# A change to a kernel

A Trainium2 kernel in Tile. Each change is traced through the code before it is run; then its result is given, and at the end why.

## The inputs

From the reference program:

~~~python
D_MODEL = 2048
BATCH = 1
SEQ = 256
DEPTH = 2
N_META = 16
N_MIXERS = 2
N_RWKV = (DEPTH + 1) // 2
N_GLA = DEPTH // 2
D_FF = 4 * D_MODEL
NORM_EPS = 1e-6
RW_HEAD = 64
RW_HEADS = D_MODEL // RW_HEAD
RW_DECAY_LORA = 96
RW_AAA_LORA = 96
RW_MV_LORA = 64
RW_GATE_LORA = 256
RW_GN_EPS = 64e-5
GLA_HEADS = 4
GLA_DK = D_MODEL // 2
GLA_DV = D_MODEL
GLA_HK = GLA_DK // GLA_HEADS
GLA_HV = GLA_DV // GLA_HEADS
GLA_GATE_LORA = 16
GLA_TAU = 16.0
GLA_CHUNK = 64
GLA_HEAD_EPS = 1e-5
GLA_IN = 2 * GLA_DK + 2 * GLA_DV + GLA_GATE_LORA
kernel_name = 'meta_rwkv7_gla_sqrelu_hybrid'
_drawn_inputs = setup_inputs
def setup_inputs(seed: int = 0) -> dict:
    key = jax.random.key(seed)
    ks = iter(jax.random.split(key, 48))
    f32 = jnp.float32
    D = D_MODEL
    def nrm(shape, scale):
        return jax.random.normal(next(ks), shape, f32) * scale
    def unif(shape, lo, hi):
        return jax.random.uniform(next(ks), shape, f32, lo, hi)
    return {
        'x': nrm((BATCH, SEQ, D), 1.0),
        'meta': nrm((N_META, D), 1.0),
        'norm_mix': 1.0 + nrm((DEPTH, D), 0.05),
        'norm_mlp': 1.0 + nrm((DEPTH, D), 0.05),
        'norm_f': 1.0 + nrm((D,), 0.05),
        'mlp_w1': nrm((DEPTH, D, D_FF), D ** -0.5),
        'mlp_w2': nrm((DEPTH, D_FF, D), D_FF ** -0.5),
        'rw_mix': unif((N_RWKV, 6, D), 0.0, 1.0),
        'rw_w_rkv': nrm((N_RWKV, 3, D, D), D ** -0.5),
        'rw_w0': unif((N_RWKV, D), -6.0, -0.5),
        'rw_w1': nrm((N_RWKV, D, RW_DECAY_LORA), D ** -0.5),
        'rw_w2': nrm((N_RWKV, RW_DECAY_LORA, D), 0.5 * RW_DECAY_LORA ** -0.5),
        'rw_a0': nrm((N_RWKV, D), 0.1),
        'rw_a1': nrm((N_RWKV, D, RW_AAA_LORA), D ** -0.5),
        'rw_a2': nrm((N_RWKV, RW_AAA_LORA, D), RW_AAA_LORA ** -0.5),
        'rw_v0': nrm((N_RWKV - 1, D), 0.1),
        'rw_v1': nrm((N_RWKV - 1, D, RW_MV_LORA), D ** -0.5),
        'rw_v2': nrm((N_RWKV - 1, RW_MV_LORA, D), RW_MV_LORA ** -0.5),
        'rw_g1': nrm((N_RWKV, D, RW_GATE_LORA), D ** -0.5),
        'rw_g2': nrm((N_RWKV, RW_GATE_LORA, D), RW_GATE_LORA ** -0.5),
        'rw_k_k': 0.85 + nrm((N_RWKV, D), 0.05),
        'rw_k_a': 1.0 + nrm((N_RWKV, D), 0.05),
        'rw_r_k': nrm((N_RWKV, RW_HEADS, RW_HEAD), 0.1),
        'rw_ln_w': 1.0 + nrm((N_RWKV, D), 0.05),
        'rw_ln_b': nrm((N_RWKV, D), 0.01),
        'rw_w_o': nrm((N_RWKV, D, D), D ** -0.5),
        'gla_w_in': nrm((N_GLA, D, GLA_IN), D ** -0.5),
        'gla_w_a2': nrm((N_GLA, GLA_GATE_LORA, GLA_DK), GLA_GATE_LORA ** -0.5),
        'gla_b_a': nrm((N_GLA, GLA_DK), 0.1),
        'gla_gn_w': 1.0 + nrm((N_GLA, GLA_DV), 0.05),
        'gla_w_o': nrm((N_GLA, GLA_DV, D), GLA_DV ** -0.5),
    }
def setup_inputs(seed=0):
    import zlib
    import numpy as np
    out = dict(_drawn_inputs(seed))
    spreads = {}
    factors = {'rw_w1': 3.741, 'rw_w2': 3.787, 'rw_ln_b': 8.0, 'gla_b_a': 3.003, 'gla_gn_w': 3.212}
    for name, (base, spread) in spreads.items():
        noise = np.random.default_rng([zlib.crc32(name.encode()), seed]).standard_normal(out[name].shape)
        drawn = base * np.exp(spread * noise) if base else spread * noise
        out[name] = __import__('jax').numpy.asarray(drawn.astype(out[name].dtype))
    for name, factor in factors.items():
        out[name] = (out[name] * factor).astype(out[name].dtype)
    return out
~~~

## The kernel

This version passes the check below. Parts that the changes do not touch are left out, as marked.

~~~python
from contextlib import ExitStack
import numpy as np
import concourse.bass as bass
import concourse.tile as tile
from concourse import mybir
from concourse._compat import with_exitstack
F32 = mybir.dt.float32
F32R = mybir.dt.float32r
AF = mybir.ActivationFunctionType
ALU = mybir.AluOpType
AX = mybir.AxisListType
PSUM = bass.MemoryType.PSUM
DRAM = bass.MemoryType.DRAM
P = 128
D = 2048
KT = D // P
NMETA = 16
SEQ = 256
T = NMETA + SEQ
TQ = 320
FF = 4 * D
NHB = FF // D
HEAD = 64
NG = 4
C = 64
NC4 = 4
DECAY = float(np.exp(-0.5))
NORM_EPS = 1e-6
GN_EPS = 64e-5
HK = 256
HV = 512
GH = 4
TAU = 16.0
HEAD_EPS = 1e-5
VEC = ["norm_mix0", "norm_mix1", "norm_mlp0", "norm_mlp1", "norm_f", "mix0", "mix1", "mix2", "mix3",
       "mix4", "mix5", "w0", "a0", "k_k", "k_a", "r_k", "ln_w", "ln_b", "gn_w"]
VI = {n: i for i, n in enumerate(VEC)}
class Kern:
    def __init__(self, ctx, tc, ap):
        self.ctx, self.tc, self.nc, self.ap = ctx, tc, tc.nc, ap
        self.cp = ctx.enter_context(tc.tile_pool(name="cp", bufs=1))
        self.wp = ctx.enter_context(tc.tile_pool(name="wp", bufs=1))
        self.ps = ctx.enter_context(tc.tile_pool(name="ps", bufs=1, space=PSUM))
        self.dp = ctx.enter_context(tc.tile_pool(name="dp", bufs=1, space=DRAM))
        self.uid = 0
        self.hp = ctx.enter_context(tc.tile_pool(name="hp", bufs=1))
        self.xp = ctx.enter_context(tc.tile_pool(name="xp", bufs=1))
        self.hres = self.t(self.hp, [P, KT, T], "hres")
        self.raw_bufs, self.hi_bufs = 3, 2
        self.split_parts = 1
    def nm(self, s):
        self.uid += 1
        return f"{s}_{self.uid}"
    def t(self, pool, shape, tag, bufs=1, dt=F32):
        return pool.tile(shape, dt, tag=tag, bufs=bufs, name=self.nm(tag))
    def xs(self, pool):
        if pool is not self.xp:
            return [self.t(pool, [P, 2, T], "x", KT, F32R) for _ in range(KT)]
        pairs = [self.t(pool, [P, 4, T], "x", KT // 2, F32R) for _ in range(KT // 2)]
        return [p[:, 2 * i : 2 * i + 2] for p in pairs for i in range(2)]
    def pt(self, tag, bufs):
        return self.ps.tile([P, 512], F32, tag=tag, bufs=bufs, name=self.nm(tag))
    def pj(self):
        return self.pt("pj", 2)
    def pm(self):
        return self.pt("pm", 1)
    def ptr(self):
        return self.pt("pt", 2)
    def pry(self):
        return self.pt("pry", 1)
    def pu(self):
        return self.pt("pu", 2)
    def vec(self, name, j):
        c = VI[name] * KT + j
        return self.vecs[:, c : c + 1]
    def consts(self):
# ... lines 77 to 80 left out
        self.bones = self.cst[:, 128:256]
# ... lines 82 to 96 left out
        for e in (NORM_EPS, GN_EPS, HEAD_EPS):
            x = self.t(self.cp, [P, 1], f"eps{len(self.eps)}")
            nc.vector.memset(x, e)
            self.eps[e] = x
    def wload(self, src, prio=2000):
        nc = self.nc
        with self.tc.high_priority(offset=prio) if prio else ExitStack():
# ... lines 104 to 113 left out
        return hi, lo
    def mm3(self, out, hi, lo, ws, xh, xl, first, last):
        nc = self.nc
        nc.tensor.matmul(out, hi[:, ws], xh, start=first, stop=False)
        nc.tensor.matmul(out, hi[:, ws], xl, start=False, stop=False)
        nc.tensor.matmul(out, lo[:, ws], xh, start=False, stop=last)
    def proj(self, srcs, x, n, off=0, bank=None):
        ps = bank() if bank else self.pj()
        nk = 8 * len(srcs)
        for i, s in enumerate(srcs):
            hi, lo = self.wload(s)
            for j in range(8):
                kt = 8 * i + j
                xt = x[kt]
                self.mm3(ps[:, :n], hi, lo, slice(j * P, (j + 1) * P), xt[:, 0, off : off + n],
                         xt[:, 1, off : off + n], kt == 0, kt == nk - 1)
        return ps[:, :n]
# ... lines 131 to 143 left out
    def joined(self, pool, halves):
        nc = self.nc
        a, b = halves
        c = self.t(pool, [P, SEQ], "cj", 2)
        nc.scalar.copy(c, b)
        nc.vector.tensor_tensor(out=c, in0=a, in1=c, op=ALU.add)
        return c
    def addto(self, h, halves):
        for a in halves:
            self.nc.vector.tensor_tensor(out=h, in0=a, in1=h, op=ALU.add)
    def proj32(self, srcs, x, n):
        nc = self.nc
        ps = self.pj()
        for i, s in enumerate(srcs):
            with self.tc.high_priority(offset=2000):
                raw = self.t(self.wp, [P, 1024], "raw", self.raw_bufs)
                nc.sync.dma_start(raw, s)
            for j in range(8):
                kt = 8 * i + j
                nc.tensor.matmul(ps[:, :n], raw[:, j * P : (j + 1) * P], x(kt), start=kt == 0, stop=kt == 8 * len(srcs) - 1)
        return ps[:, :n]
    def rstd_from(self, pool, ss, n, scale, eps, tag, bufs=1):
        nc = self.nc
        r = self.t(pool, [P, n], tag, bufs)
        nc.scalar.activation(r, ss, AF.Ln, scale=scale, bias=self.eps[eps])
        nc.scalar.activation(r, r, AF.Exp, scale=-0.5)
        return r
    def prep(self, tmp, kt, h, gname, xt, acc, n):
        nc = self.nc
        g = self.vec(gname, kt)
        nc.scalar.mul(xt[:, 0, :n], h, g)
        nc.vector.scalar_tensor_tensor(out=xt[:, 1, :n], in0=h, scalar=g, in1=xt[:, 0, :n].bitcast(F32),
                                       op0=ALU.mult, op1=ALU.subtract)
        self.sqacc(tmp, kt, h, acc, n)
    def sqacc(self, tmp, kt, h, acc, n, bufs=1):
        nc = self.nc
        if kt == 0:
            nc.scalar.activation(acc[:, :n], h, AF.Square)
        else:
            sq = self.t(tmp, [P, T], "sq", bufs)
            nc.scalar.activation(sq[:, :n], h, AF.Square)
            nc.vector.tensor_tensor(out=acc[:, :n], in0=acc[:, :n], in1=sq[:, :n], op=ALU.add)
    def accstd(self, pool, acc, n, tag="acc", bufs=1):
        ss = self.pm()
        self.nc.tensor.matmul(ss[:, :n], self.ones, acc[:, :n], start=True, stop=True)
        return self.rstd_from(pool, ss[:, :n], n, 1.0 / D, NORM_EPS, tag, bufs)
    def mlp(self, layer, x, rstd, hres, off, done):
# ... lines 191 to 193 left out
        with ExitStack() as es:
            hp = es.enter_context(tc.tile_pool(name=f"hid{layer}", bufs=1, side="right", reuse_waits="tile"))
# ... lines 196 to 209 left out
            def down(b, hid):
                for f in range(KT):
                    src = [w2[f, 2 * b + i] for i in range(2)]
                    self.addto(hres[:, f, off:], self.projw(src, hid) if n == SEQ else [self.proj(src, hid, n)])
                    if b == NHB - 1:
                        done(f)
# ... lines 216 to 221 left out
    def rwkv(self, done):
        nc, tc, ap = self.nc, self.tc, self.ap
        tt = lambda o, a, b, op=ALU.mult: nc.vector.tensor_tensor(out=o, in0=a, in1=b, op=op)
        hres = self.hres
        outer = ExitStack()
        rp = outer.enter_context(tc.tile_pool(name="rw", bufs=1, reuse_waits="tile"))
# ... lines 228 to 230 left out
        rr = [self.t(rp, [P, T], f"r{i}") for i in range(KT)]
        WC = self.t(rp, [P, KT, NC4], "WC")
        early = ExitStack()
        ep = early.enter_context(tc.tile_pool(name="early", bufs=1, side="right", reuse_waits="tile"))
        early2 = ExitStack()
        e2 = early2.enter_context(tc.tile_pool(name="early2", bufs=1, side="right", reuse_waits="tile"))
# ... lines 237 to 256 left out
        def mixed(o, kt, i):
            nc.vector.scalar_tensor_tensor(out=o, in0=d[:, kt], scalar=self.vec(f"mix{i}", kt), in1=hnp[:, kt, 1:],
                                           op0=ALU.mult, op1=ALU.add)
        def hl(mt, xm):
            nc.scalar.copy(mt[:, 0], xm)
            tt(mt[:, 1], xm, mt[:, 0].bitcast(F32), ALU.subtract)
        def mix1(i, mt, kt):
            xm = self.t(e2, [P, T], "xm", 2)
            mixed(xm, kt, i)
            hl(mt, xm)
        def mix(i, pool):
            out = [self.t(pool, [P, 2, T], "x", KT, F32R) for _ in range(KT)]
            for kt in range(KT):
                mix1(i, out[kt], kt)
            return out
        def mix32(i, pool):
            x = [self.t(pool, [P, 2, T], "x", KT) for _ in range(KT // 2)]
            for kt in range(KT):
                mixed(x[kt // 2][:, kt % 2], kt, i)
            return lambda kt: x[kt // 2][:, kt % 2]
# ... lines 277 to 279 left out
        NR = KT // 2
# ... lines 281 to 286 left out
        for kt in range(KT):
# ... lines 288 to 293 left out
            hl(xr[kt], xm)
            hi, lo = self.wload(ap["w_r0"][kt], 0)
            for f in range(NR):
                self.mm3(pss[f], hi, lo, slice(f * P, f * P + P), xr[kt][:, 0], xr[kt][:, 1], kt == 0, kt == KT - 1)
        for kt in range(KT):
            tt(d[:, kt], hnp[:, kt, :T], hnp[:, kt, 1:], ALU.subtract)
        for f in range(NR):
            nc.scalar.copy(rr[f], pss[f])
        xw = mix32(1, ep)
        xa = mix32(4, ep)
        tc.keep_in_program_order(nc.scalar.preload_act_table_set("sigmoid_and_others"))
        for f in (NR, NR + 1):
            nc.scalar.copy(rr[f], self.proj(pair(wr, f), xr, T))
        tw = self.t(e2, [P, T], "tw")
        nc.scalar.activation(tw, self.proj32(pair(lw, 0), xw, T), AF.Tanh)
        ta = self.t(e2, [P, T], "ta")
        nc.scalar.copy(ta, self.proj32(pair(lw, 1), xa, T))
        def lora(f):
            l2 = self.t(e2, [96, 2, P], "l2", 2)
            nc.sync.dma_start(l2, ap["lora2"][f])
            st = self.t(ep, [P, 2, T], "ca", 2)
            zw, za = self.pm(), self.pry()
            nc.tensor.matmul(zw[:, :T], l2[:, 0], tw[:96], start=True, stop=True)
            nc.tensor.matmul(za[:, :T], l2[:, 1], ta[:96], start=True, stop=True)
            sg = self.t(ep, [P, T], "iW", 2)
            nc.scalar.activation(sg, zw[:, :T], AF.Sigmoid, bias=self.vec("w0", f))
            nc.scalar.activation(st[:, 1], za[:, :T], AF.Sigmoid, bias=self.vec("a0", f))
            nc.vector.tensor_tensor_scan(out=st[:, 0], data0=m64, data1=sg, initial=0.0, op0=ALU.mult, op1=ALU.add)
            nc.sync.dma_start(cad[f], st.rearrange("p a t -> p (a t)"))
        xg = mix32(5, ep)
        for f in range(NR + 2, KT):
            nc.scalar.copy(rr[f], self.proj(pair(wr, f), xr, T))
            if f == NR + 2:
                for i in range(2):
# ... lines 328 to 331 left out
        tc.keep_in_program_order(nc.scalar.preload_act_table_set("natural_log_exp_and_others"))
        five = lambda x: x[:, :TQ].rearrange("p (c t) -> p c t", c=5)
        bks, ars = ([self.t(ep, [P, 5, 2, C], n, 2) for _ in range(2)] for n in ("bk", "ar"))
        kks, iWs = ([self.t(ep, [P, TQ], n, 2) for _ in range(2)] for n in ("kk", "iW"))
# ... lines 336 to 340 left out
                nc.gpsimd.memset(x[:, T:], 0.0)
            nc.gpsimd.memset(kxs[i][:, :, T:], 0.0)
            nc.gpsimd.memset(Wfs[i][:, T + 1 :], 0.0)
            nc.gpsimd.memset(Wfs[i][:, 0:1], 1.0)
        left = ExitStack()
        slot = lambda tag, n: self.t(self.wp if tag in ("hi", "lo", "raw") else self.xp if tag == "x" else lp, [P, n], tag,
                                     dict(ring=2, hi=2, lo=2, raw=self.raw_bufs, x=KT // 2)[tag])
        order = [(c, g) for g in range(4) for c in range(2)] + [(c, g) for c in (2, 3) for g in range(4)]
        order += [(4, g) for g in range(4)]
        loaded = []
        def uload(c, g):
            t = slot("ring", 1024).rearrange("p (a f n) -> p a f n", a=2, f=4)
            for i, d in enumerate((bkd, ard)):
                nc.sync.dma_start(t[:, i], d[c][:, 4 * g : 4 * g + 4])
            return t
        def more():
            if order:
                loaded.append((uload(*order[0]), *order.pop(0)))
        for f in range(KT):
            r = rr[f]
            bk, ar, kk, iW, kx, Wf = (b[f % 2] for b in (bks, ars, kks, iWs, kxs, Wfs))
            W = Wf[:, 1:]
            ps = self.proj(pair(wk, f), xk, T, bank=self.ptr if f % 2 else None)
            ca = self.t(ep, [P, 2, T], "ca", 2)
            nc.sync.dma_start(ca.rearrange("p a t -> p (a t)"), cad[f])
            sq = self.t(ep, [P, T], "sq", 2)
            nc.scalar.activation(W[:, :T], ca[:, 0], AF.Exp, scale=-DECAY)
            nc.scalar.activation(iW[:, :T], ca[:, 0], AF.Exp, scale=DECAY)
            nc.scalar.mul(kk[:, :T], ps, self.vec("k_k", f))
            nc.scalar.activation(sq, kk[:, :T], AF.Square)
            kn = kx[:, 0, :T]
            nc.scalar.activation(kn, ca[:, 1], AF.Identity, scale=self.vec("k_a", f), bias=self.omka[:, f : f + 1])
            ss = self.pm()[:, :T]
            nc.tensor.matmul(ss, self.bones, sq, start=True, stop=True)
            nc.scalar.activation(sq, ss, AF.Ln, bias=self.tiny)
            nc.scalar.activation(sq, sq, AF.Exp, scale=-0.5)
            tt(kn, ps, kn)
            nc.vector.scalar_tensor_tensor(out=kk[:, :T], in0=sq, scalar=1e12, in1=kk[:, :T], op0=ALU.min, op1=ALU.mult)
            tt(ar[:, :, 0], five(kk), five(Wf))
            nc.scalar.copy(ar[:, :, 0, 0], kk[:, ::C])
            tt(kx[:, 1, :T], kk[:, :T], ca[:, 1])
            tt(bk.rearrange("p c s t -> p s c t"), kx.rearrange("p s (c t) -> p s c t", c=5),
# ... lines 383 to 387 left out
            nc.vector.scalar_tensor_tensor(out=r, in0=r, scalar=self.vec("r_k", f), in1=kn, op0=ALU.mult, op1=ALU.mult)
            nc.scalar.copy(WC[:, f], W[:, C - 1 : 4 * C : C])
            if f == 3:
                xv = self.xs(self.xp)
                for kt in range(KT):
                    mix1(3, xv[kt], kt)
                early2.close()
                lp = left.enter_context(tc.tile_pool(name="rec0", bufs=1, reuse_waits="tile"))
                AMs = [self.t(lp, [P, 32, P], f"AM{c}") for c in range(2)]
                more()
                more()
        early.close()
        rec = ExitStack()
        kp = rec.enter_context(tc.tile_pool(name="rec", bufs=1, side="right", reuse_waits="tile"))
        AMs += [self.t(kp, [P, 32, P], f"AM{c}") for c in range(2, NC4)]
        AMr = self.t(kp, [64, 32, 64], "AMr")
        TA, X, T2 = (self.t(kp, [P, 32, 32], n) for n in ("TA", "X", "T2"))
        X4 = self.t(kp, [64, 16, 32], "X4")
        sb = self.t(kp, [P, KT, HEAD], "S")
        amof = lambda c: AMs[c] if c < NC4 else AMr
        def scores(t, c, g, bank):
            n = C if c < NC4 else 32
            pv = [bank().rearrange("p (h m) -> p h m", h=4)[: 2 * n, :, : 2 * n] for _ in range(2)]
            for p in range(4):
                for q in range(2):
                    rows = slice(64 * q, 64 * q + 64)
                    ar = t[rows, 1, p].rearrange("p (s t) -> p s t", s=2)[:, :, :n]
                    for u in range(2):
                        nc.tensor.matmul(pv[q][n * u : n * u + n, p], t[rows, 0, p, C * u : C * u + n], ar,
                                         start=True, stop=True)
            pe(0.95)
            return lambda: mask(c, g, pv, n)
        def mask(c, g, pv, n):
            mk = self.maskA if c < NC4 else self.maskR
            for q in range(2):
                dve(0.73 if c < NC4 else 0.44)
                tt(amof(c)[:, 8 * g + q : 8 * g + 8 : 2], pv[q], mk.unsqueeze(1).to_broadcast([2 * n, 4, 2 * n]))
        upd = lambda n: self.t(kp, [P, 256], "upd", 1)[:, :n]
        cost = lambda n: 0.19 + 0.00103 * n
        clock = [0.0, 0.0]
        todo, slack = [], [0.6]
        def pe(us):
            clock[0] += us
            fill()
        def dve(us):
            clock[1] = max(clock) + us
        def fill(all=False):
            while todo:
                if todo[0][1] is None:
                    todo[0][1] = next(todo[0][0], "end")
                c = todo[0][1]
                if c == "end":
                    todo.pop(0)
                    continue
                if not all and clock[1] + c > clock[0] + slack[0]:
                    return
                clock[1] = max(clock[1], clock[0] - 2.0) + c
                todo[0][1] = None
        def eliminate(X, n, rows):
            k = rows.stop - rows.start
            x = X[rows]
            for s in range(1, n - 1):
                a, m = n - 1 - s, s
                yield cost(a * m)
                w = upd(a * m)[rows].rearrange("p (a b) -> p a b", a=a)
                tt(w, x[:, s + 1 : n, s : s + 1].to_broadcast([k, a, m]), x[:, s : s + 1, :m].to_broadcast([k, a, m]))
                yield cost(a * m)
                tt(x[:, s + 1 : n, :m], x[:, s + 1 : n, :m], w, ALU.add)
        def invert(i):
            bands = [(2 * i + a, b) for a in range(2) for b in range(2)]
            diag = lambda c, u: AMs[c][64 + 32 * u : 96 + 32 * u, :, 32 * u : 32 * u + 32]
            halves = (slice(0, 16), slice(16, 32))
            for b, (c, u) in enumerate(bands):
                nc.scalar.copy(TA[32 * b : 32 * b + 32], diag(c, u))
            for k in halves:
                yield 1.15
                nc.vector.transpose(X[:, k], TA.rearrange("p h t -> p t h")[:, k])
            nc.gpsimd.memset(X.rearrange("p a b -> p (a b)")[:, ::33], 1.0)
            yield from eliminate(X, 32, slice(0, P))
            for k in halves:
                yield 1.15
                nc.vector.transpose(T2.rearrange("p h s -> p s h")[:, k], X.rearrange("p t s -> p s t")[:, k])
            for k in halves:
                yield 1.15
                nc.vector.transpose(TA.rearrange("p h t -> p t h")[:, k], X[:, k])
            for b, (c, u) in enumerate(bands):
                nc.scalar.copy(diag(c, u), TA[32 * b : 32 * b + 32])
            nc.scalar.copy(X[64:96], T2[0:32])
        def invert_short():
            a = AMr[32:64, :, 0:16].rearrange("p h t -> p t h")
            yield 1.15
            nc.vector.transpose(X4[32:64], a)
            nc.gpsimd.memset(X4[32:64].rearrange("p a b -> p (a b)")[:, ::33], 1.0)
            yield from eliminate(X4, 16, slice(32, 64))
            yield 1.15
            nc.vector.transpose(a, X4[32:64])
        def merge1(i, banks):
            for a in range(2):
                am, t11, qs, pq = AMs[2 * i + a], (X, T2)[a], (TA, X)[a], banks[a]()
                for h in range(32):
                    o, k = 32 * (h % 4), 32 * (h // 4)
                    nc.tensor.matmul(pq[o : o + 32, k : k + 32], am[64:96, h, 32:64], t11[64:96, h], start=True, stop=True)
                for j in range(4):
                    nc.scalar.copy(qs[96:128, j::4], pq[32 * j : 32 * j + 32, :256].rearrange("p (h t) -> p h t", h=8))
        def merge2(i, banks):
            for a in range(2):
                am, qs, pq = AMs[2 * i + a], (TA, X)[a], banks[a]()
                for h in range(32):
                    o, k = 32 * (h % 4), 32 * (h // 4)
                    nc.tensor.matmul(pq[o : o + 32, k : k + 32], qs[96:128, h], am[96:128, h, 32:64], start=True, stop=True)
                for j in range(4):
                    nc.scalar.copy(am[64:96, j::4, 32:64], pq[32 * j : 32 * j + 32, :256].rearrange("p (h t) -> p h t", h=8))
        half = lambda x: x.rearrange("p (h v) -> p h v", h=8)
        uvs, ras, bkts, rys, BKz, ARz, pSs = {}, {}, {}, {}, {}, {}, {}
        def geom(c):
            full = c < NC4
            n = C if full else 32
            lo, up = slice(0, n), slice(n, 2 * n)
            return full, n, C if full else T - NC4 * C, amof(c), lo, up, (up, lo)
        def bload(z, c):
            BKz[z] = slot("ring", 1024).rearrange("p (f n) -> p f n", f=8)
            nc.sync.dma_start(BKz[z], bkd[c][:, 8 * z : 8 * z + 8])
        def aload(z, c):
            ARz[z, c] = slot("x", 1024).rearrange("p (f n) -> p f n", f=8)
            nc.sync.dma_start(ARz[z, c], ard[c][:, 8 * z : 8 * z + 8])
        def centre(z, c, tags):
            full, n, nr = geom(c)[:3]
            w = 2 * C if full else nr
            uv = [slot(tag, 1024).rearrange("p (h v) -> p h v", h=16) for tag in tags]
            for i, x in enumerate(uv):
                uvs[z, c + i] = x
            if not full:
                nc.gpsimd.memset(uv[0][: 2 * n], 0.0)
            pvs = [self.ptr() for _ in range(2)]
            for j, pv in enumerate(pvs):
                for p in range(4):
                    nc.tensor.matmul(pv[:w, p * P : p * P + P], hres[:, 8 * z + 4 * j + p, c * C : c * C + w], self.cent,
                                     start=True, stop=True)
            pe(1.95)
            for i, x in enumerate(uv):
                for j, pv in enumerate(pvs):
                    nc.scalar.copy(x[:nr, 8 * j : 8 * j + 8], half(pv[i * C : i * C + nr]))
        def keys(z, c):
            bkts[z] = slot("lo", 1024).rearrange("p (f n) -> p f n", f=8)
            for j in range(2):
                pb = self.ptr()
                for p in range(4):
                    nc.tensor.transpose(pb[:, p * P : p * P + P], BKz[z][:, 4 * j + p], self.ident)
                nc.scalar.copy(bkts[z][:, 4 * j : 4 * j + 4], pb.rearrange("p (f n) -> p f n", f=4))
            pe(1.05)
        def sides(z, c):
            full, n, nr, am, lo, up, at = geom(c)
            ra, uv = ras[z, c], uvs[z, c]
            nc.scalar.mul(uv[up, 0::2], ra[at[0]], -1.0)
            dve(0.65)
            nc.vector.tensor_scalar(out=uv[up, 1::2], in0=ra[at[1]], scalar1=-1.0, scalar2=None, op0=ALU.mult)
        def inner1(z, c, i):
            full, n, nr, am, lo, up, at = geom(c)
            nc.tensor.matmul(ras[z, c][at[i % 2], i // 2], am[:n, 16 * z + i, :n], uvs[z, c][:n, i], start=i < 2,
                             stop=c == 0 and i > 13)
        def inner(z, c):
            ras[z, c] = half(self.pj())
            for i in range(16):
                inner1(z, c, i)
            pe(1.0)
        def state(z, c):
            full, n, nr, am, lo, up, at = geom(c)
            AR, ra = ARz[z, c], ras[z, c]
            ry = rys[z, c] = half((self.pry if z else self.pm)())
            def a_part(p, q):
                rows = slice(64 * q, 64 * q + 64)
                nc.tensor.matmul(ra[at[q], p], AR[rows, p, :n], sb[rows, 8 * z + p], start=False, stop=p == 7)
            def r_part(p, q):
                rows = slice(64 * q, 64 * q + 64)
                nc.tensor.matmul(ry[rows, p, :nr], sb[rows, 8 * z + p], AR[rows, p, C : C + nr], start=p == 0, stop=False)
            if full:
                for p in range(8):
                    for q, part in ((0, a_part), (1, r_part), (1, a_part), (0, r_part)):
                        part(p, q)
            else:
                for part in (a_part, r_part):
                    for p in range(8):
                        for q in range(2):
                            part(p, q)
            pe(1.1)
            sides(z, c)
        def solve(z, c):
            full, n, nr, am, lo, up, at = geom(c)
            uv, pu = uvs[z, c], half(self.pu())
            nu = n if full else 16
            both = c < 3
            if c < NC4:
                ras[z, c + 1] = half(self.pj())
            for p in range(8):
                for i in (2 * p, 2 * p + 1):
                    o = n * (1 - i % 2)
                    nc.tensor.matmul(pu[o : o + nu, p], am[up, 16 * z + i, :nu], uv[up, i], start=True, stop=True)
                for i in (2 * p, 2 * p + 1) if both else ():
                    inner1(z, c + 1, i)
            pe(1.1)
            nc.scalar.copy(uv[n : n + nu, 0::2], pu[n : n + nu])
            dve(0.65)
            nc.vector.tensor_copy(uv[n : n + nu, 1::2], pu[0:nu])
            if c == 3:
                for i in range(16):
                    inner1(z, 4, i)
                pe(1.0)
        def learn(z, c):
            uv, pS = uvs[z, c], half(self.pu())
            for i in range(16):
                k = slice(64 * (i % 2), 64 * (i % 2) + 64)
                nc.tensor.matmul(pS[k, i // 2], bkts[z][:, i // 2, k], uv[:, i], start=i < 2, stop=i > 13)
            s, w = sb[:, 8 * z : 8 * z + 8], WC[:, 8 * z : 8 * z + 8, c].unsqueeze(2).to_broadcast([P, 8, HEAD])
            pe(1.05)
            if c:
                dve(0.69)
                tt(s, pS, s, ALU.add)
            dve(0.69)
            tt(s, s if c else pS, w)
        def emit(z, c):
            full, n, nr, am, lo, up, at = geom(c)
            uv, ry = uvs[z, c], rys[z, c] if c else half((self.pry if z else self.pm)())
            for i in range(16):
                k = slice(64 * (i % 2), 64 * (i % 2) + 64)
                nc.tensor.matmul(ry[k, i // 2, :nr], uv[: 2 * n, i], am[: 2 * n, 16 * z + i, n : n + nr],
                                 start=c == 0 and i < 2, stop=i > 13)
            pe(1.05)
            nc.scalar.copy(hres[:, 8 * z : 8 * z + 8, c * C : c * C + nr], ry[:, :, :nr])
        gw = lambda f: AMs[0 if f < 15 else 1].rearrange("p a b -> p (a b)")[:, f % 15 * T : f % 15 * T + T]
        g2s = {}
        def gate(f):
            if f % 4 == 0:
                g2s[f // 4] = slot("raw", 1024).rearrange("p (f i n) -> p f i n", f=4, i=2)
                nc.sync.dma_start(g2s[f // 4], ap["g2"][f : f + 4].rearrange("f p i n -> p f i n"))
            pg = self.ptr()[:, :T]
            for i in range(2):
                nc.tensor.matmul(pg, g2s[f // 4][:, f % 4, i], gs[i], start=i == 0, stop=i == 1)
            pe(1.0)
            nc.scalar.copy(gw(f), pg)
        def bonus(f):
            dve(0.5)
            nc.vector.scalar_tensor_tensor(out=rr[f], in0=rr[f], scalar=self.vec("ln_b", f), in1=gw(f), op0=ALU.add,
                                           op1=ALU.mult)
        yo = []
        ys = {}
        def variance(f):
            sq = ys[f] = self.t(kp, [P, T], "ysq", 5)
            nc.scalar.activation(sq, hres[:, f], AF.Square)
            va = self.pm()[:, :T]
            nc.tensor.matmul(va, self.bones, sq, start=True, stop=True)
            nc.scalar.activation(sq, va, AF.Ln, scale=1.0 / HEAD, bias=self.eps[GN_EPS])
            nc.scalar.activation(sq, sq, AF.Exp, scale=-0.5)
        def scaled(f):
            sq = ys[f]
            nc.vector.scalar_tensor_tensor(out=sq, in0=hres[:, f], scalar=self.vec("ln_w", f), in1=sq, op0=ALU.mult,
                                           op1=ALU.mult)
            nc.sync.dma_start(hres[:, f], ap["hT"][:, f])
            tt(sq, sq, gw(f))
            tt(sq, sq, rr[f], ALU.add)
            nc.scalar.copy(yo[f][:, 0], sq)
        def low(f):
            tt(yo[f][:, 1], ys[f], yo[f][:, 0].bitcast(F32), ALU.subtract)
        srcs = [s for f in range(KT) for s in pair(wv, f)] + [ap["rw_oK"][k] for k in range(KT)]
        weights = []
        def ahead():
            if srcs:
                weights.append(self.wload(srcs.pop(0)))
        def v_proj(f):
            ps = self.pj()[:, :T]
            for i in range(2):
                hi, lo = weights.pop(0)
                for j in range(8):
                    if j == 2 and (f, i) != (KT - 1, 1):
                        ahead()
                    kt = 8 * i + j
                    self.mm3(ps, hi, lo, slice(j * P, j * P + P), xv[kt][:, 0], xv[kt][:, 1], kt == 0, kt == KT - 1)
                    yield
            nc.scalar.copy(hres[:, f], ps)
        def unit():
            m = scores(*loaded.pop(0), self.pu if len(order) % 2 else self.ptr)
            more()
            return m
        self.split_parts = 2
        ahead()
        with tc.manual_schedule(engines={mybir.EngineType.PE, mybir.EngineType.DVE}):
            later, step, mstep = [], 0, None
            at = [16 * f + s for f in range(KT) for s in ((4, 9, 14) if f < 2 else (4, 12) if f in (2, 12, 13) else (12,) if 3 < f < 12 else ())]
            for f in range(KT):
                for _ in v_proj(f):
                    step += 1
                    pe(0.376)
                    if step % 8 == 3 and step < 16 * KT - 4:
                        dve(1.34)
                    for x in [x for x in later if x[0] <= step]:
                        later.remove(x)
                        x[1]()
                    if step in at:
                        later.append((step + 4, unit()))
                        if step == 44:
                            later.append((49, lambda: todo.append([invert(0), None])))
                    if step % 16 == (14 if f < 2 else 12):
                        rk = (self.pry if f % 2 else self.pm)()[:, :T]
                        nc.tensor.matmul(rk, self.bones, rr[f], start=True, stop=True)
                        pe(0.66)
                        later.append((16 * f + 21, lambda f=f, rk=rk: (dve(0.44), tt(rr[f], rk, hres[:, f]))))
                    if step > 50 and not todo and mstep is None:
                        mstep = step + 18
                    if step == mstep:
                        merge1(0, (self.ptr, self.ptr))
                        pe(1.4)
                    if mstep and step == mstep + 4:
                        merge2(0, (self.ptr, self.ptr))
                        pe(1.4)
                    if mstep and step == max(mstep + 6, 194):
                        todo.append([invert(1), None])
                    if step == 249:
                        bload(0, 0)
                        centre(0, 0, ("x", "x"))
                    if step == 252:
                        keys(0, 0)
            for x in later:
                x[1]()
            if mstep is None or mstep + 6 >= 16 * KT:
                raise RuntimeError(f"{mstep}")
            slack[0] = 0.25
            inner(0, 0)
            sides(0, 0)
            bload(1, 0)
            centre(1, 0, ("x", "x"))
            aload(0, 1)
            aload(1, 1)
            for c in range(5):
                if c:
                    state(0, c)
                    learn(1, c - 1)
                    emit(1, c - 1)
                    if c < 3:
                        aload(1, c + 1)
                if c < 3:
                    bload(0, c + 1)
                solve(0, c)
                if c:
                    state(1, c)
                else:
                    inner(1, 0)
                    sides(1, 0)
                if c < NC4:
                    keys(1, c)
                    learn(0, c)
                emit(0, c)
                solve(1, c)
                if c < 3:
                    bload(1, c + 1)
                    keys(0, c + 1)
                    if c:
                        aload(0, c + 1)
                if c == 0:
                    for z in range(2):
                        centre(z, 2, ("x", "hi"))
                if c == 1:
                    for f in range(8):
                        gate(f)
                    fill(True)
                    merge1(1, (self.ptr, self.ptr))
                    pe(1.4)
                    gate(8)
                    gate(9)
                    merge2(1, (self.ptr, self.ptr))
                    pe(1.4)
                    todo.append([invert_short(), None])
                if c == 2:
                    for z in range(2):
                        centre(z, 4, ("x",))
                    for f in range(10):
                        bonus(f)
                if c == 3:
                    fill(True)
                    aload(0, 4)
                    aload(1, 4)
            ahead()
            yo += self.xs(self.xp)
            gate(10)
            emit(1, 4)
            variance(0)
            gate(11)
            variance(1)
            gate(12)
            scaled(0)
            variance(2)
            gate(13)
            low(0)
            gate(14)
            gate(15)
            ahead()
            scaled(1)
            NB = 7
            pss = [b()[:, :T] for b in (self.pj, self.pj, self.ptr, self.ptr, self.pu, self.pu, self.pry)]
            for kt in range(KT):
                if kt + 2 < KT:
                    if kt + 2 > 9:
                        bonus(kt + 2)
                    scaled(kt + 2)
                if kt + 1 < KT:
                    low(kt + 1)
                hi, lo = weights.pop(0)
                for f in range(NB):
                    if f == 3 and kt + 3 < KT:
                        variance(kt + 3)
                    self.mm3(pss[f], hi, lo, slice(f * P, f * P + P), yo[kt][:, 0], yo[kt][:, 1], kt == 0, kt == KT - 1)
                if kt < KT - 2:
                    ahead()
# ... lines 799 to 801 left out
        for f in range(KT):
            ps = pss[f] if f < NB else self.proj(pair(ap["rw_o"], f), yo, T)
            tt(hres[:, f], ps, hres[:, f], ALU.add)
            done(f)
        outer.close()
    def gla(self, x, rstd, hres, done):
        nc, tc, ap = self.nc, self.tc, self.ap
        tt = lambda o, a, b, op=ALU.mult: nc.vector.tensor_tensor(out=o, in0=a, in1=b, op=op)
        es = ExitStack()
        gp = es.enter_context(tc.tile_pool(name="gla", bufs=1, side="right", reuse_waits="tile"))
        win = ap["gla_in"]
        pair = lambda f: [win[f, 0], win[f, 1]]
        gc = self.t(gp, [P, 832], "gc")
        nc.sync.dma_start(gc, ap["gcst"])
# ... lines 816 to 828 left out
        KX = [self.t(gp, [P, 2, ext[i]], f"KX{i}") for i in range(4)]
        for i in range(4):
            nc.gpsimd.memset(KX[i][:, :, NMETA + C * (i + 1) :], 0.0)
        VV = [[self.t(gp, [P, 3, HV], f"V{n}{i}", 1, F32R) for n in "hl"] for i in range(2)]
# ... lines 833 to 835 left out
        A = self.t(gp, [P, 3, 2, SEQ], "A", 1, F32R)
        nc.gpsimd.memset(A[:, 2].bitcast(F32), 0.0)
        def hl(h, l, src):
            nc.scalar.copy(h, src)
            tt(l, src, h.bitcast(F32), ALU.subtract)
        for hd in range(GH):
            Q = self.t(gp, [P, 2, SEQ], "Q", 2)
# ... lines 843 to 883 left out
            VH, VL = VV[hd % 2]
# ... lines 885 to 951 left out
def trunk(ctx, tc, ap):
    K = Kern(ctx, tc, ap)
    nc = tc.nc
    out, hres = ap["out"], K.hres
    st = {}
    def operand(gname, off, pool):
        def f(kt):
            if kt == 0:
                p = pool()
                st["x"] = K.xs(p)
                st["acc"] = K.t(K.sp, [P, T], "acc")
            K.prep(K.sp, kt, hres[:, kt, off:], gname, st["x"][kt], st["acc"], T - off)
        return f
    def x2():
        K.x2p = K.sp = ctx.enter_context(tc.tile_pool(name="x2", bufs=1, side="right", reuse_waits="tile"))
        return K.x2p
# ... lines 968 to 973 left out
    def last(kt):
        if kt == 0:
            st["acc"] = K.t(K.sp, [P, T], "acc")
        h = hres[:, kt, NMETA:]
        K.sqacc(K.sp, kt, h, st["acc"], SEQ)
        nc.scalar.mul(h, h, K.vec("norm_f", kt))
# ... lines 980 to 985 left out
def _tiles(w):
    k, f = w.shape
    return np.ascontiguousarray(w.reshape(k // 1024, 8, P, f // P, P).transpose(3, 0, 2, 1, 4)).reshape(
        f // P, k // 1024, P, 1024)
def _pad(w, cols):
    out = np.zeros((w.shape[0], cols), w.dtype)
    out[:, : w.shape[1]] = w
    return out
def _cols(v):
    return v.reshape(-1, P).T
# ... lines 996 to 1014 left out
def kernel(**inputs):
# ... lines 1016 to 1050 left out
    ap = {k: nc.dram_tensor(k + "_d", v.shape, _mybir.dt.from_np(v.dtype), kind="ExternalInput").ap()
          for k, v in arr.items()}
    ap["out"] = nc.dram_tensor("out_d", (P, KT, n), F32, kind="ExternalOutput").ap()
# ... lines 1054 to 1059 left out
~~~

## The check

Each version is built for the chip and then run in the instruction-level simulator with its race detector on. The run must end, and the outputs must be finite and agree with the reference within bounds. A version can fail by a data race, a semaphore race, a deadlock, NaN or inf, wrong values, a read of memory that it has not written, or a refusal by the build. The simulator fills memory that was never written with NaN and refuses most reads of bytes that still belong to an earlier tile. Tile gives a tile its slot at its first write; tiles of one tag take their slots in the order in which the code first writes them, while other ready work may be reordered; a deadlock over slots is found when the kernel is built. The race detector takes semaphore waits and drains, with what follows from them, as order. Queue order serves between TensorE's matmuls and transposes, except in the row-tile case below; on another engine it does not order a compute instruction's write after an earlier compute instruction's read, whatever the distance. It also counts as data races, when nothing orders them, two engines on one PSUM bank and 32-partition quadrant, reads included; two matmuls from different row tiles of one tiling mode into one bank and quadrant; and two Pool instructions in which different Q7 cores both read or both write the same 16 partitions, the cores being counted from each operand's start partition. A wait on an engine's compute instruction covers its earlier compute instructions. Most reads of SBUF or PSUM bytes last written under another tensor's name are refused, padding included.

## Change 1, to the kernel above

~~~diff
--- before.py
+++ after.py
@@ -344,7 +344,7 @@
             nc.gpsimd.memset(Wfs[i][:, 0:1], 1.0)
         left = ExitStack()
         slot = lambda tag, n: self.t(self.wp if tag in ("hi", "lo", "raw") else self.xp if tag == "x" else lp, [P, n], tag,
-                                     dict(ring=2, hi=2, lo=2, raw=self.raw_bufs, x=KT // 2)[tag])
+                                     dict(ring=3, hi=2, lo=2, raw=self.raw_bufs, x=KT // 2)[tag])
         order = [(c, g) for g in range(4) for c in range(2)] + [(c, g) for c in (2, 3) for g in range(4)]
         order += [(4, g) for g in range(4)]
         loaded = []
@@ -356,6 +356,10 @@
         def more():
             if order:
                 loaded.append((uload(*order[0]), *order.pop(0)))
+        def bsum(f):
+            rk = self.pu()[:, :T]
+            nc.tensor.matmul(rk, self.bones, rr[f], start=True, stop=True)
+            nc.scalar.copy(rr[f], rk)
         for f in range(KT):
             r = rr[f]
             bk, ar, kk, iW, kx, Wf = (b[f % 2] for b in (bks, ars, kks, iWs, kxs, Wfs))
@@ -370,6 +374,8 @@
             nc.scalar.activation(sq, kk[:, :T], AF.Square)
             kn = kx[:, 0, :T]
             nc.scalar.activation(kn, ca[:, 1], AF.Identity, scale=self.vec("k_a", f), bias=self.omka[:, f : f + 1])
+            if f:
+                bsum(f - 1)
             ss = self.pm()[:, :T]
             nc.tensor.matmul(ss, self.bones, sq, start=True, stop=True)
             nc.scalar.activation(sq, ss, AF.Ln, bias=self.tiny)
@@ -393,16 +399,20 @@
                     mix1(3, xv[kt], kt)
                 early2.close()
                 lp = left.enter_context(tc.tile_pool(name="rec0", bufs=1, reuse_waits="tile"))
-                AMs = [self.t(lp, [P, 32, P], f"AM{c}") for c in range(2)]
+                AMs = [self.t(lp, [P, 32, P], "AM0")]
                 more()
                 more()
+            if f == 8:
+                more()
+        bsum(KT - 1)
         early.close()
         rec = ExitStack()
         kp = rec.enter_context(tc.tile_pool(name="rec", bufs=1, side="right", reuse_waits="tile"))
-        AMs += [self.t(kp, [P, 32, P], f"AM{c}") for c in range(2, NC4)]
+        AM2, AM1, AM3 = (self.t(kp, [P, 32, P], f"AM{c}") for c in (2, 1, 3))
+        AMs += [AM1, AM2, AM3]
         AMr = self.t(kp, [64, 32, 64], "AMr")
         TA, X, T2 = (self.t(kp, [P, 32, 32], n) for n in ("TA", "X", "T2"))
-        X4 = self.t(kp, [64, 16, 32], "X4")
+        X4 = T2.rearrange("p a b -> p (a b)")[0:64, :512].rearrange("p (a b) -> p a b", a=16)
         sb = self.t(kp, [P, KT, HEAD], "S")
         amof = lambda c: AMs[c] if c < NC4 else AMr
         def scores(t, c, g, bank):
@@ -425,7 +435,7 @@
         upd = lambda n: self.t(kp, [P, 256], "upd", 1)[:, :n]
         cost = lambda n: 0.19 + 0.00103 * n
         clock = [0.0, 0.0]
-        todo, slack = [], [0.6]
+        todo, slack = [], [1.0]
         def pe(us):
             clock[0] += us
             fill()
@@ -470,9 +480,11 @@
             for k in halves:
                 yield 1.15
                 nc.vector.transpose(TA.rearrange("p h t -> p t h")[:, k], X[:, k])
+            yield 1.3
             for b, (c, u) in enumerate(bands):
-                nc.scalar.copy(diag(c, u), TA[32 * b : 32 * b + 32])
-            nc.scalar.copy(X[64:96], T2[0:32])
+                (nc.scalar.copy if b < 2 else nc.vector.tensor_copy)(diag(c, u), TA[32 * b : 32 * b + 32])
+            yield 0.65
+            nc.vector.tensor_copy(X[64:96], T2[0:32])
         def invert_short():
             a = AMr[32:64, :, 0:16].rearrange("p h t -> p t h")
             yield 1.15
@@ -481,22 +493,21 @@
             yield from eliminate(X4, 16, slice(32, 64))
             yield 1.15
             nc.vector.transpose(a, X4[32:64])
-        def merge1(i, banks):
-            for a in range(2):
-                am, t11, qs, pq = AMs[2 * i + a], (X, T2)[a], (TA, X)[a], banks[a]()
-                for h in range(32):
-                    o, k = 32 * (h % 4), 32 * (h // 4)
-                    nc.tensor.matmul(pq[o : o + 32, k : k + 32], am[64:96, h, 32:64], t11[64:96, h], start=True, stop=True)
-                for j in range(4):
-                    nc.scalar.copy(qs[96:128, j::4], pq[32 * j : 32 * j + 32, :256].rearrange("p (h t) -> p h t", h=8))
-        def merge2(i, banks):
-            for a in range(2):
-                am, qs, pq = AMs[2 * i + a], (TA, X)[a], banks[a]()
-                for h in range(32):
-                    o, k = 32 * (h % 4), 32 * (h // 4)
-                    nc.tensor.matmul(pq[o : o + 32, k : k + 32], qs[96:128, h], am[96:128, h, 32:64], start=True, stop=True)
-                for j in range(4):
-                    nc.scalar.copy(am[64:96, j::4, 32:64], pq[32 * j : 32 * j + 32, :256].rearrange("p (h t) -> p h t", h=8))
+        def merge(c, bank, second, ve=False):
+            am, t11, qs, pq = AMs[c], (X, T2)[c % 2], (TA, X)[c % 2], bank()
+            for h in range(32):
+                o, k = 32 * (h % 4), 32 * (h // 4)
+                nc.tensor.matmul(pq[o : o + 32, k : k + 32], qs[96:128, h] if second else am[64:96, h, 32:64],
+                                 am[96:128, h, 32:64] if second else t11[64:96, h], start=True, stop=True)
+            pe(0.8)
+            for j in range(4):
+                dst = am[64:96, j::4, 32:64] if second else qs[96:128, j::4]
+                src = pq[32 * j : 32 * j + 32, :256].rearrange("p (h t) -> p h t", h=8)
+                if ve and j % 2:
+                    dve(0.42)
+                    nc.vector.tensor_copy(dst, src)
+                else:
+                    nc.scalar.copy(dst, src)
         half = lambda x: x.rearrange("p (h v) -> p h v", h=8)
         uvs, ras, bkts, rys, BKz, ARz, pSs = {}, {}, {}, {}, {}, {}, {}
         def geom(c):
@@ -615,7 +626,7 @@
             nc.scalar.copy(hres[:, 8 * z : 8 * z + 8, c * C : c * C + nr], ry[:, :, :nr])
         gw = lambda f: AMs[0 if f < 15 else 1].rearrange("p a b -> p (a b)")[:, f % 15 * T : f % 15 * T + T]
         g2s = {}
-        def gate(f):
+        def gate(f, ve=False):
             if f % 4 == 0:
                 g2s[f // 4] = slot("raw", 1024).rearrange("p (f i n) -> p f i n", f=4, i=2)
                 nc.sync.dma_start(g2s[f // 4], ap["g2"][f : f + 4].rearrange("f p i n -> p f i n"))
@@ -623,15 +634,22 @@
             for i in range(2):
                 nc.tensor.matmul(pg, g2s[f // 4][:, f % 4, i], gs[i], start=i == 0, stop=i == 1)
             pe(1.0)
-            nc.scalar.copy(gw(f), pg)
+            if ve:
+                dve(0.44)
+                nc.vector.tensor_copy(gw(f), pg)
+            else:
+                nc.scalar.copy(gw(f), pg)
         def bonus(f):
-            dve(0.5)
             nc.vector.scalar_tensor_tensor(out=rr[f], in0=rr[f], scalar=self.vec("ln_b", f), in1=gw(f), op0=ALU.add,
                                            op1=ALU.mult)
+        def bonuses():
+            for f in range(10):
+                yield 0.52
+                bonus(f)
         yo = []
         ys = {}
         def variance(f):
-            sq = ys[f] = self.t(kp, [P, T], "ysq", 5)
+            sq = ys[f] = (TA, X)[f % 6 // 3].rearrange("p a b -> p (a b)")[:, f % 3 * T : f % 3 * T + T]
             nc.scalar.activation(sq, hres[:, f], AF.Square)
             va = self.pm()[:, :T]
             nc.tensor.matmul(va, self.bones, sq, start=True, stop=True)
@@ -657,7 +675,7 @@
             for i in range(2):
                 hi, lo = weights.pop(0)
                 for j in range(8):
-                    if j == 2 and (f, i) != (KT - 1, 1):
+                    if j == 1 and (f, i) != (KT - 1, 1):
                         ahead()
                     kt = 8 * i + j
                     self.mm3(ps, hi, lo, slice(j * P, j * P + P), xv[kt][:, 0], xv[kt][:, 1], kt == 0, kt == KT - 1)
@@ -671,12 +689,12 @@
         ahead()
         with tc.manual_schedule(engines={mybir.EngineType.PE, mybir.EngineType.DVE}):
             later, step, mstep = [], 0, None
-            at = [16 * f + s for f in range(KT) for s in ((4, 9, 14) if f < 2 else (4, 12) if f in (2, 12, 13) else (12,) if 3 < f < 12 else ())]
+            at = [16 * f + s for f in range(KT) for s in ((4, 9, 14) if f < 2 else (4, 12) if f == 2 or 8 < f < 15 else ())]
             for f in range(KT):
                 for _ in v_proj(f):
                     step += 1
                     pe(0.376)
-                    if step % 8 == 3 and step < 16 * KT - 4:
+                    if step % 8 == 2 and step < 16 * KT - 4:
                         dve(1.34)
                     for x in [x for x in later if x[0] <= step]:
                         later.remove(x)
@@ -685,20 +703,14 @@
                         later.append((step + 4, unit()))
                         if step == 44:
                             later.append((49, lambda: todo.append([invert(0), None])))
-                    if step % 16 == (14 if f < 2 else 12):
-                        rk = (self.pry if f % 2 else self.pm)()[:, :T]
-                        nc.tensor.matmul(rk, self.bones, rr[f], start=True, stop=True)
-                        pe(0.66)
-                        later.append((16 * f + 21, lambda f=f, rk=rk: (dve(0.44), tt(rr[f], rk, hres[:, f]))))
+                    if step % 16 == 12:
+                        later.append((16 * f + 21, lambda f=f: (dve(0.44), tt(rr[f], rr[f], hres[:, f]))))
                     if step > 50 and not todo and mstep is None:
-                        mstep = step + 18
-                    if step == mstep:
-                        merge1(0, (self.ptr, self.ptr))
-                        pe(1.4)
-                    if mstep and step == mstep + 4:
-                        merge2(0, (self.ptr, self.ptr))
-                        pe(1.4)
-                    if mstep and step == max(mstep + 6, 194):
+                        mstep = step + 8
+                    if mstep and step - mstep in (0, 1, 5, 6):
+                        k = step - mstep
+                        merge(k % 5, self.pry if k % 5 else self.pm, k > 4)
+                    if mstep and step == max(mstep + 8, 245):
                         todo.append([invert(1), None])
                     if step == 249:
                         bload(0, 0)
@@ -721,6 +733,12 @@
                     state(0, c)
                     learn(1, c - 1)
                     emit(1, c - 1)
+                    if c == 1:
+                        centre(1, 2, ("x", "hi"))
+                    if c == 2:
+                        merge(3, self.ptr, False)
+                    if c == 3:
+                        centre(1, 4, ("x",))
                     if c < 3:
                         aload(1, c + 1)
                 if c < 3:
@@ -742,24 +760,22 @@
                     if c:
                         aload(0, c + 1)
                 if c == 0:
-                    for z in range(2):
-                        centre(z, 2, ("x", "hi"))
+                    centre(0, 2, ("x", "hi"))
                 if c == 1:
-                    for f in range(8):
+                    for f in range(5):
                         gate(f)
+                    for f in range(5, 8):
+                        gate(f, True)
                     fill(True)
-                    merge1(1, (self.ptr, self.ptr))
-                    pe(1.4)
-                    gate(8)
+                    merge(2, self.ptr, False, True)
+                    gate(8, True)
                     gate(9)
-                    merge2(1, (self.ptr, self.ptr))
-                    pe(1.4)
+                    merge(2, self.ptr, True, True)
                     todo.append([invert_short(), None])
+                    todo.append([bonuses(), None])
                 if c == 2:
-                    for z in range(2):
-                        centre(z, 4, ("x",))
-                    for f in range(10):
-                        bonus(f)
+                    merge(3, self.ptr, True)
+                    centre(0, 4, ("x",))
                 if c == 3:
                     fill(True)
                     aload(0, 4)
~~~

### Trace

1. Hunks in order.
 - `slot`: tag `ring` goes from 2 to 3 slots of 4 KiB in `lp`.
 - `bsum(f)`: new matmul of `rr[f]` into a `pu` bank, then an ACT copy back to `rr[f]`; called one trip late, and for 15 after the loop.
 - `AMs`: AM1 moves from `lp` to `kp`; a third `more()` at f == 8; X4 becomes a view of T2.
 - `slack` 0.6 to 1.0; `invert` moves three copies to DVE, with yields.
 - `merge(c, bank, second, ve)` replaces `merge1`/`merge2`.
 - `gate` gains a DVE evacuation; `bonuses` generator; `variance` keeps `ys` in TA and X.
 - `ahead()` at j == 1; `at`, `mstep` and the invert(1) trigger change; the `rk` matmul leaves `v_proj`'s loop.
 - `centre(1, 2)`, `centre(1, 4)`, the merges of chunk 3 and the bonuses move.

2. Space. `lp` loses AM1 (32·128·4 = 16384 bytes) and gains 4096. `kp` gains 16384 and loses X4 (2048) and `ysq` (5·1088 = 5440). Net: −12288 + 8896 = −3392 bytes. While `early` is open, `lp` is smaller than before. No pressure arises.

3. Is the AM naming right? `for c in (2, 1, 3)` unpacks into `AM2, AM1, AM3`, and `AMs += [AM1, AM2, AM3]` after `[AM0]` gives indices 0..3. AM1's first write is a mask inside the manual schedule, after `kp` opens. `gw(14)` ends at 15·272 = 4080 ≤ 4096.

4. Does the third `more()` read DRAM not yet written? The third order entry is (0, 1), so g = 1, rows f = 4..7. At the end of trip 8, trips 0..8 have been written. Count of units: f = 0, 1 give 6, f = 2 gives 2, f = 9..14 give 12; 20 in all, equal to 8 + 8 + 4 entries. Ring tile 4 is requested in `unit()` after `scores` of tile 1, so a slot comes free. The last unit is at step 236, its mask at 240, before `bload` at 249.

5. `bsum`: does anything still need the old `rr[f-1]`? Its trip ends with `out=r ... scalar r_k`, before the call in the next trip. The product is summed over the head by `bones` and copied back. The later `tt(rr[f], rr[f], hres[:, f])` at step 16f+21 follows `v_proj(f)`'s copy at 16f+16; f = 15 runs in the leftover loop, before any `emit` overwrites hres. The value equals the old `rk * hres`. `pu` is one of the eight existing banks and its operands are F32 SBUF.

6. Can `mstep` come too late and raise? invert(0) costs 4.6 + 2.3 for transposes, 60·0.19 + 2·0.00103·4960 = 21.62 for elimination, and 1.95 new: 30.47. At step 48 two masks leave DVE 1.46 ahead, so with slack 1.0 the work needs 30.93 of PE time net of other DVE cost. Steps 49 to 208: PE 160·0.376 + 8·0.95 = 67.76; DVE 20·1.34 + 10·0.44 + 8·1.46 = 42.88; net 24.88. f = 13 adds 6.016 + 1.9 − 2.68 − 0.44 − 1.76 = 3.04, giving 27.92. In f = 14, at its 14th step, 5.264 + 1.9 − 4.0 = 3.16 passes the missing 3.01. That is step 238, so `mstep` is about 246.

7. Merges then fall at 246, 247, 251, 252, and invert(1) at 254. The raise needs `mstep + 6 >= 256`, that is 250; invert(1) needs `mstep <= 248`. A cost of 1.15 or 1.3 above slack 1.0 can waste up to 0.3 when a `dve` call finds its clock behind. Step 240's `pe` runs before its mask and offers 3.92 against 3.01, about 0.9 of margin. The trigger is tight but reached.

8. Does invert(1) overwrite merge data? It is queued two steps after the last second-stage merge of chunk 1; its first write to TA is emitted after those matmuls read `qs[96:128]`. The four steps call `merge(0, pm, False)`, `merge(1, pry, False)`, then the same with True, since k % 5 is 0, 1, 0, 1. Each second stage reads what its first stage's copies wrote.

9. Does X4 on T2 destroy t11 of chunk 3? For c = 3, t11 is `T2[64:96]`, read by `merge(3, ptr, False)` at c == 2, after `invert_short` is queued. `invert_short` touches only `X4[32:64]`, which is T2 partitions 32..63, `upd` rows 32..63 and `AMr[32:64]`. `T2[0:32]` was copied to `X[64:96]` within invert(1), flushed by `fill(True)`. Partitions 64..95 are untouched. The tensor name is T2 for both, so no foreign bytes are read.

10. Chunk 3's intermediate sits in `X[96:128]`; chunk 2's t11 in `X[64:96]` and its intermediate in `TA[96:128]`. Between the two stages of chunk 3 nothing writes X. Both stages precede `solve(0, 3)`. `inner1(z, 3)` inside `solve(z, 2)` reads AM3 rows 0..63, while the merge writes rows 64..95, columns 32..63.

11. Engine rules for the new DVE copies: one PSUM or SBUF input, SBUF output, 32 or 128 partitions at multiples of 32. The Trainium skill's PSUM page makes two engines on one bank and quadrant a collision; in `merge` ACT takes j even and DVE j odd, hence different quadrants, and Tile orders accesses to one tile. In each merge all 32 matmuls share one row tile (64..95, or 96..127); a later merge gets the bank only after the copies.

12. `variance`: slots f % 6, with 3·272 = 816 ≤ 1024 per tile. At trip kt, f = kt+3 is written while kt+1 and kt+2 live; the slot's former user is kt−3. The last merge readers of TA and X come earlier.

13. Slot order: x allocations keep their sequence: uv00, uv01, uv10, uv11, A01, A11, u02, u12, A12, and so on. `centre(1, 2)` stays ahead of `aload(1, 2)` and before `solve(1, 1)`, which uses uv(1, 2). `centre(1, 4)` reads hres columns 256..271, written by `emit` only at c = 4, and precedes `solve(1, 3)`. `hi` keeps its order.

14. `ahead()` at j == 1 asks for the hi slot of the previous weight, whose matmuls are already issued; `dve(1.34)` at step % 8 == 2 matches. wload's lines are partly left out. `bonuses` is queued after gates 0..9 and flushed by `fill(True)` at c == 3; the rest of the bonuses follow gates 10..15.

15. Weighing: the riskiest new access is X4 over T2 while chunk 3 still needs T2. `X4[32:64]` against `t11[64:96]` closes it. The timing model's margin of under one microsecond is the other weak point, but it holds. No fault was found; a pass is forecast.

Verdict before the run: it passes the check (chance of passing: 82 in 100).

### Result

The version passed the check. It also gave the right result on a Trainium2 chip.

## Why change 1 passed

A near version produced NaN or inf:

~~~text
NonfiniteError: bkd_5_79 has 65536 nan elements, 100%
~~~

From that version to this one:

~~~diff
--- before.py
+++ after.py
@@ -401,6 +401,8 @@
                 lp = left.enter_context(tc.tile_pool(name="rec0", bufs=1, reuse_waits="tile"))
                 AMs = [self.t(lp, [P, 32, P], "AM0")]
-                for _ in range(3):
-                    more()
+                more()
+                more()
+            if f == 8:
+                more()
         bsum(KT - 1)
         early.close()
~~~

The easiest place to break is the third `more()`. `order` begins (0, 0), (1, 0), (0, 1), so its third entry makes `uload` read `d[c][:, 4 * g : 4 * g + 4]` with c = 0, g = 1: feature tiles 4 to 7 of `bkd` and `ard`. Each trip f supplies its own tile; the stores themselves most likely stand in the left-out lines after the `bk` and `ar` writes.

This version makes the call under `if f == 8:`, after trips 4 to 7, so in program order the stores come before the load. The first two calls need only g = 0, tiles 0 to 3, and stay at the end of trip 3.

The near version made all three calls in trip 3. Tile then sees a read of DRAM that no earlier instruction wrote, and nothing can wait for stores issued later. The view `t` gives 1024 columns as 2 × 4 × 128, so one operand is 128 × 4 × 128 = 65536 elements: exactly the message's count, all of it NaN, in a `bkd` tensor. The deciding rule is the check's, that never-written memory holds NaN, together with the code's order.

The trace in hindsight. Step 4 decided it: it named "the third order entry is (0, 1)", rows 4 to 7, and found those trips finished at f == 8. The near version's run shows that this was the live risk. Its counts recompute: 6 + 2 + 12 = 20 units against 8 + 8 + 4 entries, and the last mask at step 240. Step 6 also recomputes: 30.47 of cost, 24.88 net, trigger at step 238, `mstep` 246. Step 4 rests on store lines that are left out, without saying so; step 14 says it for `wload`. The pass settles the doubt of step 7 about the `mstep` raise, since the build went through.

To carry over. When a prefetch from a DRAM scratch tensor is deepened inside the loop that fills it, work out which slices the added load reads and confirm that the trips storing them come earlier in program order.
